# A change to a kernel

A Trainium2 kernel in raw Bass. Each change is traced through the code before it is run; then its result is given, and at the end why.

## The inputs

From the reference program:

~~~python
D_MODEL = 2048
BATCH = 1
SEQ = 256
DEPTH = 1
DEC_BATCH = 8
DEC_SEQ = 4
PAST_LEN = 256
PAGE_SIZE = 128
GDN_HEADS = 8
GDN_DK = 128
GDN_DV = 128
GDN_CONV = 4
GDN_CHUNK = 64
GDN_QK_W = GDN_HEADS * GDN_DK
GDN_V_W = GDN_HEADS * GDN_DV
DSA_HEADS = 8
DSA_KV_HEADS = 2
DSA_HEAD_DIM = 128
IDX_HEADS = 8
IDX_DIM = 64
IDX_SCALE = IDX_HEADS ** -0.5 * IDX_DIM ** -0.5
DSA_TOPK = 256
Q_BLOCK = 128
ROPE_THETA = 500000.0
ROPE_FRACTION = 4
D_FF = 5632
FFN_CONV = 3
NORM_EPS = 1e-6
kernel_name = "hybrid_gdn_dsa_convffn_decode_step"
~~~

The reference program's inputs, by name, type and shape:

~~~text
x_prompt: float32 [1, 256, 2048]
x_sample: float32 [8, 4, 2048]
c_prompt: float32 [1, 2048]
c_sample: float32 [8, 2048]
cache_k: float32 [1, 20, 128, 2, 128]
cache_v: float32 [1, 20, 128, 2, 128]
cache_idx_k: float32 [1, 20, 128, 64]
page_table: int32 [8, 2]
state_gdn: float32 [1, 8, 8, 128, 128]
state_gdn_conv: float32 [1, 8, 3, 3072]
state_ffn_conv: float32 [1, 8, 2, 11264]
w_ada: float32 [1, 2048, 12288]
b_ada: float32 [1, 12288]
g_norm1: float32 [1, 2048]
w_in: float32 [1, 2048, 10328]
w_gdn_conv: float32 [1, 4, 3072]
a_log: float32 [1, 8]
dt_bias: float32 [1, 8]
g_gdn_norm: float32 [1, 128]
w_gdn_out: float32 [1, 1024, 2048]
w_dsa_out: float32 [1, 1024, 2048]
w_o: float32 [1, 2048, 2048]
g_norm2: float32 [1, 2048]
w_up: float32 [1, 2048, 11264]
w_ffn_conv: float32 [1, 3, 11264]
b_ffn_conv: float32 [1, 11264]
w_down: float32 [1, 5632, 2048]
g_final: float32 [2048]
~~~

## The kernel

This version passes the check below. Parts that the changes do not touch are left out, as marked.

~~~python
from contextlib import ExitStack
import numpy as np
import concourse.bass as bass
from concourse import mybir
P = 128
D_MODEL, SEQ, DB, TS = 2048, 256, 8, 4
PAGE, PAST, NPOOL = 128, 256, 20
H, DK, CONV = 8, 128, 4
QH, KV, HD = 8, 2, 128
IH, ID = 8, 64
D_FF, FCONV = 5632, 3
ROPE_THETA, EPS = 500000.0, 1e-6
# ... lines 13 to 26 left out
LV = 7
# ... lines 28 to 137 left out
def constants():
# ... lines 139 to 144 left out
    c["lev"] = np.stack([((i >> (l + 1)) == (j >> (l + 1))) & (((i >> l) & 1) == 1) & (((j >> l) & 1) == 0)
                         for l in range(LV)], 1).astype(f)
# ... lines 147 to 189 left out
CONST_SIZE = {"ident": P, "ones": P, "folds": TB * NCP, "eps": 1, "one": 1, "neg": P, "lev": LV * P, "neg_s": P, "lev_s": 2 * P, "pnm": NS, "maskb": DB * NS,
# ... lines 191 to 194 left out
def decoder_step(nc, A, O):
# ... lines 196 to 199 left out
    with ctx:
# ... lines 201 to 220 left out
        lev = cv["lev"].rearrange("p (l i) -> p l i", l=LV)
# ... lines 222 to 301 left out
        kt_c = jp.take("kt_c", [P, DB, KV, L_S])
        p_tm = jp.take("p_tm", [P, 2, DB, P])
        sc_p = jp.take("sc_p", [P, P + SEQ])
        wk_p = Place(jp.at - 4 * (P + SEQ) - 4 * 2 * DB * P).take("wk_p", [P, P + SEQ])
        assert jp.at <= z_at
        zp = Place(z_at)
        sm_a = zp.take("sm_a", [H, N])
        sm_b = zp.take("sm_b", [H, N])
        sm_t = zp.take("sm_t", [H, 2, N])
        rel = zp.take("rel", [P, 4, SEQ])
        assert zp.at <= dsa_at
        tp = Place(tail_at)
        v_c = tp.take("v_c", [P, DB, PAST // PAGE, KV * HD])
        iqm = tp.take("iqm", [P, 2, DB // 2, IH // 2, NS])
        np_ = Place(rows_at)
        sq = np_.take("sq", [P, 2, N])
        ht_at = np_.at
        hs = Place(ht_at).take("hs", [P, KT, NS])
        np_.at += 4 * HB * N
        hf = np_.take("hf", [P, HB, SEQ])
        amul = np_.take("amul", [P, KT, NC])
        c_f = np_.take("c_f", [P, KT, NCP])
        gp = Place(ring_at + 2 * 4 * KS * CT * P)
        bt = gp.take("bt", [P, 2, 4, P])
        tt = gp.take("tt", [P, 8, P])
        dec = Place(gp.at).take("dec", [P, 4, P])
        x_p = gp.take("x_p", [P, 4, P])
        kend = gp.take("kend", [P, 4, P])
        nv = gp.take("nv", [P, 4, P])
        assert gp.at <= rest_at
        sq_ = Place(rest_at)
        sqp = sq_.take("sqp", [P, 2 * H, SEQ])
        sqs = sq_.take("sqs", [P, 2 * H, NS])
        assert sq_.at <= qkv_at
        gq = Place(tail_at)
        st = gq.take("st", [P, 2, DB, P])
        rows_q = Place(gq.at).take("rows_q", [H, 4, H, NS])
        kmask = gq.take("kmask", [P, DB, P])
        qkd = gq.take("qkd", [P, 4, P])
        o_t = gq.take("o_t", [P, 4, P])
        u_t = gq.take("u_t", [P, 2, P])
        st_p = gq.take("st_p", [P, 2, P])
        st_fin = gq.take("st_fin", [P, 2, P])
        r_1 = gq.take("r_1", [P, 2, P])
        gs = Place(dead_at)
        kqv = gs.take("kqv", [P, 3, P])
        e_s = Place(gs.at).take("e_s", [P, P])
        x_s = gs.take("x_s", [P, P])
        qkd_s = gs.take("qkd_s", [P, P])
        bt_s = gs.take("bt_s", [P, 2, P])
        tt_s = gs.take("tt_s", [P, 2, P])
        nv_s = gs.take("nv_s", [P, P])
        ks_c = gs.take("ks_c", [P, 2, P])
        r_s = gs.take("r_s", [P, P])
        u_s = gs.take("u_s", [P, P])
        o_s = gs.take("o_s", [P, P])
        junk = gs.take("junk", [P, P])
        assert gs.at <= dead_end, (gs.at, dead_end)
        NT = 2 * H + 2
        sm = Place(small_at)
        tb = sm.take("tb", [P, 8, NT])
        ln_t = sm.take("ln_t", [P, 2, NT])
        ik_t = sm.take("ik_t", [P, NT])
        fb = sm.take("fb", [P, 2, DB])
        eend = sm.take("eend", [P, H * DB + 2 * H])
        em = sm.take("em", [H, 2, H])
        ssq = sm.take("ssq", [P, 4])
        rsq = sm.take("rsq", [P, 4])
        ssq_s = sm.take("ssq_s", [P, 1])
# ... lines 371 to 376 stand in the diff
        rows_m = rows[:, 1:3, 0:SEQ]
        mix = Place(qkv_at + 2 * H * N * 4).take("mix_hi", [P, KT, N], f32r)
        fa = Place(qkv_at)
        act_hi = fa.take("act_hi", [P, 4 * FC, N], f32r)
        act_lo = fa.take("act_lo", [P, 4 * FC, N], f32r)
        assert fa.at <= dsa_at
        fp = Place(dsa_at)
        y_g = fp.take("y_g", [P, CT, N])
        y_v = fp.take("y_v", [P, CT, N])
        ftl = fp.take("ftl", [P, 2 * FT, HI_F])
        fpt = fp.take("fpt", [P, 2 * FT, FCONV - 1])
        assert fp.at <= rows_at
        fh = Place(np_.at)
        hcx = fh.take("hcx", [P, 2 * FT, NS])
        htmp = Place(ht_at).take("htmp", [P, 2 * FT, DB])
        for q_ in (pl, gq, tp, fh):
            assert q_.at <= nc.sbuf_usable_end, (q_.at, nc.sbuf_usable_end)
        bank = [ctx.enter_context(nc.psum_tensor(f"bank{i}", [P, 512], f32)) for i in range(8)]
        def sem(name):
            return ctx.enter_context(nc.semaphore(name))
        raw_in = [sem(f"raw_in{i}") for i in range(RAW)]
        raw_free = [sem(f"raw_free{i}") for i in range(RAW)]
        hi_ready = sem("hi_ready")
        lo_ready, lo_dve = sem("lo_ready"), sem("lo_dve")
        ring_free = sem("ring_free")
        cond_cp = sem("cond_cp")
        cond_done = sem("cond_done")
        grp_free = [sem(f"grp_free{i}") for i in range(4)]
        c_in = sem("c_in")
        const_in, x_in, out_done = sem("const_in"), sem("x_in"), sem("out_done")
        x_back = [sem("x_back0"), sem("x_back1")]
        c_ready = sem("c_ready")
        sq_ready, sq_used, ssq_ready, rs_ready = sem("sq_ready"), sem("sq_used"), sem("ssq_ready"), sem("rs_ready")
        xr_ready, sq_sum = sem("xr_ready"), sem("sq_sum")
        x_in2 = sem("x_in2")
        h_t, h_hi_ready, h_lo_ready = sem("h_t"), sem("h_hi_ready"), sem("h_lo_ready")
        hs_t, hs_hi, hs_lo = sem("hs_t"), sem("hs_hi"), sem("hs_lo")
        conv_w, conv_y, conv_used, conv_z = sem("conv_w"), sem("conv_y"), sem("conv_used"), sem("conv_z")
        small_done = sem("small_done")
        row_dve, row_act = sem("row_dve"), sem("row_act")
        G = {n: sem("gdn_" + n) for n in (
            "pe rq tr sq ssq ln rowm e dec kend nv t bt xs us s1c r1 o rs on ot og oh ol spout").split()}
        Q = {n: sem("quad_" + n) for n in "pe kqv e dec nv t bt xs ksc r us o rs on up og oh ol".split()}
        sin, sout = [sem("quad_sin0"), sem("quad_sin1")], [sem("quad_sout0"), sem("quad_sout1")]
        g_steps = ["bc", "kt", "vt"] + [f"{n}{l}" for l in range(LV) for n in ("x", "dt")] + ["u0", "s1", "ks", "u1", "s2"]
        g_pe = lambda u, what: len(g_steps) * u + g_steps.index(what) + 1
        q_steps = ["kt", "vt", "x0", "dt0", "x1", "dt1", "kss", "", "", "", "kt2", "u", "oc", "ss"] + 7 * [""] + ["ot"]
        q_pe = lambda s, what, n=0: len(q_steps) * s + q_steps.index(what) + 1 + n
        ada_free, pd_done, mix_part, mix_cast = sem("ada_free"), sem("pd_done"), sem("mix_part"), sem("mix_cast")
        X = {n: sem("dsa_" + n) for n in (
            "load raw rot rotd v l8 iwt iwd sw idx rel acc iqm sidx srel ssc newk ikl kvl vt vtd clr qm "
            "s m p pn pt ptm pts o on ot end outd").split()}
        g_sig, mix_done = sem("g_sig"), sem("mix_done")
        x_done = sem("x_done")
        tap_done, tap_used, y_done, sil_done = sem("tap_done"), sem("tap_used"), sem("y_done"), sem("sil_done")
        act_done, act_hi_done, act_ready, down_done = sem("act_done"), sem("act_hi_done"), sem("act_ready"), sem("down_done")
        hist_in, hist_z = sem("hist_in"), sem("hist_z")
        y_ready = sem("y_ready")
        used = [0] * 4
        gbase = {}
        for name, groups, sets in (("ada1", KT // CT, 2), ("in", N_IN, 2), ("go", KT // CT, 4), ("wo", KT // CT, 3),
                                   ("up0", 16, 2), ("dn0", 8, 2), ("up1", 16, 2), ("dn1", 8, 2), ("up2", 12, 2), ("dn2", 8, 2)):
            gbase[name] = list(used)
            for s_ in range(sets):
                used[s_] += (groups - s_ + sets - 1) // sets
        def grp(name, sets, g, i=0, per=0):
            return g % sets, gbase[name][g % sets] + g // sets + i * (per // sets)
        stretches, uses = [], [0] * RAW
        for first, end, size in ((0, BASE["in"], RAW), (BASE["in"], BASE["ada2"], RAW_I), (BASE["mix"], BASE["go"], RAW_M), (BASE["go"], NSLOTS, RAW)):
# ... lines 446 to 592 left out
        def _(act):
# ... lines 594 to 681 left out
            def first_norms():
# ... lines 683 to 685 left out
                A_(tb[:, T_N, :], ln_t[:, 0, :], ACT.Exp, scale=0.5)
                A_(ik_t[:, :], ln_t[:, 0, :], ACT.Exp, scale=-1.0)
                A_(tb[:, T_C, :], ln_t[:, 1, :], ACT.Exp, scale=-0.5).then_inc(G["ln"], 1)
# ... lines 689 to 839 left out
            def pair_norm(u):
                act.wait_ge(G["o"], u + 1)
                unused = [r_1[:, 0, :], r_1[:, 1, :], st_p[:, 0, :], st_p[:, 1, :]]
                for ch in range(4):
                    A_(unused[ch], o_t[:, ch, :], ACT.Square, scale=t_p(T_C, u, ch), accum_out=ssq[:, ch:ch + 1])
# ... lines 845 to 853 left out
            def pair_act(u, k):
# ... lines 855 to 857 left out
                if k in range(2, 2 + 2 * LV, 2):
                    l = (k - 2) // 2
                    act.wait_ge(G["pe"], g_pe(u, f"x{l}"))
                    if l == 0:
                        act.wait_ge(G["bt"], LV * u + 2)
                    A_(x_p[:, :, :].rearrange("p c n -> p (c n)"), bank[3][:, :], ACT.Copy).then_inc(G["xs"], 1)
# ... lines 864 to 873 left out
            def quad_act(s, k):
# ... lines 875 to 880 left out
                if k in (2, 4):
                    act.wait_ge(Q["pe"], q_pe(s, f"x{k // 2 - 1}"))
                    A_(x_s[:, :], bank[7][:, 2 * P:3 * P], ACT.Copy).then_inc(Q["xs"], 1)
# ... lines 884 to 1031 left out
        def _(dve):
            V = nc.vector
            T_, S_, STT, CP = V.tensor_tensor, V.tensor_scalar, V.scalar_tensor_tensor, V.tensor_copy
# ... lines 1035 to 1044 left out
            def cond_bias(m):
# ... lines 1046 to 1048 left out
                T_(halves(ada), bank[2 * (m % 2) + 1][:, 0:CT * 2 * NCP].rearrange("p (c q n) -> p q c n", c=CT, q=2)[:, :, :, 0:NC],
                   vec[:, V_BADA:V_BADA + 2 * KT].rearrange("p (q k) -> p q k", q=2)[:, :, k:k + CT].unsqueeze(3).to_broadcast([P, 2, CT, NC]),
                   ALU.add).then_inc(grp_free[m % 2], 1)
                dve.drain()
                STT(amul[:, k:k + CT, :], ada[:, KT + k:KT + k + CT, :], 1.0, vec[:, V_G1 + k:V_G1 + k + CT].unsqueeze(2).to_broadcast([P, CT, NC]),
                    ALU.add, ALU.mult).then_inc(h_t, 1)
            def add_squares(q):
                t = 4 * q
                dve.wait_ge(sq_ready, q + 1)
                T_(sq1[:, t:t + 2, :], sq1[:, t:t + 2, :], sq1[:, t + 2:t + 4, :], ALU.add)
                dve.drain()
                T_(sq1[:, t, :], sq1[:, t, :], sq1[:, t + 1, :], ALU.add).then_inc(sq_sum, 1)
# ... lines 1061 to 1070 left out
            def samples(b):
# ... lines 1072 to 1075 left out
                T_(tb4(hs[:, k, :]), tb4(hs[:, k, :]), of_b(ada[:, k, 1:NC]), ALU.add).then_inc(hs_t, 1)
# ... lines 1077 to 1112 left out
            def scale_shift(n, sub):
                gcol = V_G1 if n == 0 else V_G2
                g_b = vec[:, gcol:gcol + KT].unsqueeze(2).to_broadcast([P, KT, NC])
                STT(amul[:, :, :], ada[:, (3 * sub + 1) * KT:(3 * sub + 2) * KT, :], 1.0, g_b, ALU.add, ALU.mult)
# ... lines 1117 to 1124 left out
                T_(tb_(hs[:, :, :]), tb_(hs[:, :, :]), of_b(ada[:, 3 * sub * KT:(3 * sub + 1) * KT, 1:NC]), ALU.add).then_inc(hs_t, 1)
                for k in range(KT):
                    dve.wait_ge(h_lo_ready, n * KT + k + 1)
                    STT(hf[:, k % HB, :], x[:, k, 0:SEQ], amul[:, k, 0:1], bank[7][:, 0:SEQ], ALU.mult, ALU.mult).then_inc(h_t, 1)
# ... lines 1129 to 1145 left out
            def sin_part(n):
# ... lines 1147 to 1152 left out
                for t_, c in tiles:
                    T_(t_, t_, bank[4 + c][:, 0:N], ALU.add)
                dve.drain()
                dve.sem_inc(X["rotd"], 1)
            def rows_part():
                dve.wait_ge(row_act, 1)
                STT(sm_t[:, 1, :], sm_t[:, 0, :], 0.0, sm_a[:, :], ALU.max, ALU.add)
                S_(sm_b[:, :], sm_b[:, :], 1.0, None, ALU.add)
                dve.drain()
                V.memset(sm_t[:, 0, :], 1.0)
                S_(sm_t[:, 1, :], sm_t[:, 1, :], heads_v[:, 0:1], -1.0, ALU.mult, ALU.mult)
                V.reciprocal(rows[:, 1, :], sm_b[:, :])
                dve.drain()
                for c in range(2):
                    V.tensor_tensor_scan(rows[:, 0, c * P:(c + 1) * P], sm_t[:, 0, 0:P], sm_t[:, 1, c * P:(c + 1) * P], 0.0,
                                         ALU.mult, ALU.add)
                CP(rows[:, 0, SEQ:SEQ + DB], sm_t[:, 1, SEQ:SEQ + DB])
                for t in range(1, TS):
                    dve.drain()
                    o_ = SEQ + t * DB
                    T_(rows[:, 0, o_:o_ + DB], rows[:, 0, o_ - DB:o_], sm_t[:, 1, o_:o_ + DB], ALU.add)
                dve.drain()
                for c in range(2):
                    S_(rows[:, 3, c * P:(c + 1) * P], rows[:, 0, c * P:(c + 1) * P], rows[:, 0, (c + 1) * P - 1:(c + 1) * P], None, ALU.subtract)
                T_(rows[:, 3, SEQ:].rearrange("p (t b) -> p t b", b=DB), rows[:, 0, SEQ:].rearrange("p (t b) -> p t b", b=DB),
                   rows[:, 0, N - DB:N].unsqueeze(1).to_broadcast([H, TS, DB]), ALU.subtract).then_inc(row_dve, 1)
            def accumulate(m):
# ... lines 1180 to 1183 left out
                if h_ == 0:
                    S_(out_, in_, w_, None, ALU.mult)
                else:
                    STT(out_, in_, w_, out_, ALU.mult, ALU.add)
# ... lines 1188 to 1214 left out
            def prompt_bias():
                T_(wk_p[:, :], wk_p[:, :], sc_p[:, :], ALU.not_equal)
                dve.drain()
                S_(sc_p[:, 0:P], causal[:, 0, 0:P], 0.0, None, ALU.is_gt)
                S_(sc_p[:, P:], causal[:, 1, :], 0.0, None, ALU.is_gt)
# ... lines 1220 to 1222 left out
                S_(bias_p[:, :], wk_p[:, :], BIG, -BIG, ALU.mult, ALU.add)
                dve.drain()
            def sample_bias():
# ... lines 1226 to 1234 left out
                S_(s_, causal_s, 0.0, None, ALU.is_gt)
# ... lines 1236 to 1238 left out
                S_(bias_s[:, :], w_, BIG, -BIG, ALU.mult, ALU.add)
# ... lines 1240 to 1246 left out
            def scores_part(u):
                dve.wait_ge(X["s"], u + 1)
                if u < KV:
                    T_(s_s[:, :], bank[4][:, 0:L_S], bias_s[:, :], ALU.add)
# ... lines 1251 to 1253 left out
                    S_(stat[:, 0, 2:3], stat[:, 2, 2:3], -(HD ** -0.5), None, ALU.mult)
# ... lines 1255 to 1262 left out
                T_(s_p[:, :], bank[4][:, 0:P + SEQ], bias_p[:, :], ALU.add)
# ... lines 1264 to 1267 left out
                S_(stat[:, 0, 0:2], stat[:, 2, 0:2], -(HD ** -0.5), None, ALU.mult)
# ... lines 1269 to 1279 left out
            def out_part(u):
                dve.wait_ge(X["o"], u + 1)
                if u < KV:
                    V.reciprocal(stat[:, 3, 2:3], stat[:, 1, 2:3])
                    dve.drain()
                    S_(o_n[:, 0, :], bank[6][:, 0:P], stat[:, 3, 2:3], None, ALU.mult)
                else:
                    V.reciprocal(stat[:, 3, 0:2], stat[:, 1, 0:2])
                    dve.drain()
                    for c in range(2):
                        S_(o_n[:, c, :], bank[6][:, c * P:(c + 1) * P], stat[:, 3, c:c + 1], None, ALU.mult)
# ... lines 1291 to 1303 left out
                    CP(do_r[:, h, 0:SEQ], bank[7][:, 0:SEQ])
                    dve.drain()
                    T_(do_r[:, LO_TILE[h], 0:SEQ], bank[7][:, 0:SEQ], do_r[:, h, 0:SEQ].bitcast(f32), ALU.subtract)
                dve.drain()
                dve.sem_inc(X["end"], 1)
            def history():
                dve.wait_ge(const_in, 80)
                h0, h1, h2 = (ccx[:, :, m * DB:(m + 1) * DB] for m in range(CONV - 1))
                wq = lambda w_: vec[:, V_WC + w_ * QKV_T:V_WC + (w_ + 1) * QKV_T].unsqueeze(2).to_broadcast([P, QKV_T, DB])
                T_(h0, h0, wq(0), ALU.mult)
                T_(ctmp[:, :, :], h1, wq(1), ALU.mult)
                dve.drain()
                T_(h0, h0, ctmp[:, :, :], ALU.add)
                T_(h1, h1, wq(0), ALU.mult)
                dve.drain()
                T_(ctmp[:, :, :], h2, wq(2), ALU.mult)
                dve.drain()
                T_(h0, h0, ctmp[:, :, :], ALU.add)
                dve.drain()
                T_(ctmp[:, :, :], h2, wq(1), ALU.mult)
                T_(h2, h2, wq(0), ALU.mult)
                dve.drain()
                T_(h1, h1, ctmp[:, :, :], ALU.add)
                dve.drain()
            def conv_taps(n):
                bs, _ = grp("in", 2, n)
                g = n - N_QKV
                t, y = 2 * g, cy[:, g % 2, :, :]
                w_of = lambda c, w_: vec[:, t + c + V_WC + w_ * QKV_T:t + c + V_WC + w_ * QKV_T + 1]
                dve.wait_ge(conv_w, g + 1)
                for c in range(CT):
                    STT(y[:, c, SEQ:], bank[2 * bs + c][:, SEQ:N], w_of(c, 3), ccx[:, t + c, :], ALU.mult, ALU.add)
                for m in range(1, CONV):
                    for c in range(CT):
                        STT(y[:, c, m:SEQ], bank[2 * bs + c][:, 0:SEQ - m], w_of(c, 3 - m), y[:, c, m:SEQ], ALU.mult, ALU.add)
                    if m == 1:
                        dve.drain()
                    for c in range(CT):
                        STT(y[:, c, SEQ + m * DB:], bank[2 * bs + c][:, SEQ:N - m * DB], w_of(c, 3 - m), y[:, c, SEQ + m * DB:],
                            ALU.mult, ALU.add)
                    dve.drain()
                dve.sem_inc(grp_free[bs], 1)
                dve.sem_inc(conv_y, 1)
            def sample_rows():
                dve.wait_ge(row_act, 2)
                for m in range(4):
                    T_(rows_q[:, m, :, :], rows[:, m, SEQ:].unsqueeze(1).to_broadcast([H, H, NS]),
                       sel[0:H, :].unsqueeze(2).to_broadcast([H, H, NS]), ALU.mult)
                for c in range(2):
                    S_(em[:, c, :], sel[0:H, :], rows[:, 2, c * P + P - 1:c * P + P], None, ALU.mult)
                dve.drain()
                dve.sem_inc(G["rq"], 1)
            def head_rows(u):
                for hh in range(2):
                    last = S_(rows_m[:, hh, :], rows[:, 0, 0:SEQ], sel[0:H, 2 * u + hh:2 * u + hh + 1], None, ALU.mult)
                last.then_inc(G["rowm"], 1)
            def first_tables():
                dve.wait_ge(G["tr"], 1)
                CP(tb[:, 0:4, :].rearrange("p m n -> p (m n)"), bank[6][:, 0:4 * NT])
                CP(eend[:, :], bank[6][:, P:P + H * DB + 2 * H])
                CP(rows[:, 3, 0:SEQ], rows_q[:, 0, :, :].rearrange("p h n -> p (h n)"))
                dve.drain()
                head_rows(0)
                S_(tb[:, T_NE, :], tb[:, T_E, :], -1.0, None, ALU.mult)
                for s in range(2):
                    S_(fb[:, s, :], cv["bcol"], t_q(T_F, s), None, ALU.mult)
                dve.drain()
            def last_tables():
                dve.wait_ge(G["ln"], 1)
# ... lines 1373 to 1378 stand in the diff
            T_(lhs8[:, :, :], sm_iw[:, SEQ:].unsqueeze(1).to_broadcast([IH, IH, NS]),
               sel[0:IH, :].unsqueeze(2).to_broadcast([IH, IH, NS]), ALU.mult)
            dve.drain()
            dve.sem_inc(X["l8"], 1)
            V.memset(vtok_s[:, :], 0.0)
            V.memset(pn_t[:, :], 0.0)
            V.memset(ccx[:, :, HI_S:], 0.0)
            dve.drain()
            dve.sem_inc(X["clr"], 1)
            dve.sem_inc(conv_z, 1)
            sin_part(0)
            cos_part(1)
            rows_part()
            sin_part(1)
            cos_part(2)
            dve.wait_ge(X["iwd"], 1)
            for hg in range(2):
                S_(wsel[:, hg, :].rearrange("p (h n) -> p h n", h=hg_), cv["tsel"].unsqueeze(1).to_broadcast([P, hg_, NS]),
                   iwc[:, hg:hg + 1], None, ALU.mult)
            sin_part(2)
            cos_part(3)
            accumulate(0)
            accumulate(1)
            sin_part(3)
            for m in range(2, IH):
                accumulate(m)
            for m in range(KV):
                CP(kt_c[:, :, m, PAST:L_S], dsa[:, QH + m, SEQ:].rearrange("p (t b) -> p b t", b=DB))
            dve.drain()
            dve.sem_inc(X["newk"], 1)
            accumulate(IH)
            accumulate(IH + 1)
            dve.wait_ge(X["sw"], 32)
            for u in range(2):
                pr = slice(ID * u, ID * (u + 1))
                CP(ik_c[pr, :, PAST:L_S], ikk[pr, SEQ:].rearrange("p (t q u) -> p q u t", q=DB // 2, u=2)[:, :, u, :])
                iqm_half(u)
                accumulate(IH + 2 + 2 * u)
                accumulate(IH + 3 + 2 * u)
            dve.drain()
            dve.sem_inc(X["iqm"], 1)
            accumulate(2 * IH - 2)
            accumulate(2 * IH - 1)
            cos_part(5)
            T_(sc_p[:, 0:P], sc_p[:, 0:P], causal[:, 0, 0:P], ALU.min)
            T_(sc_p[:, P:], sc_p[:, P:], causal[:, 1, :], ALU.min)
            dve.drain()
            prompt_rounds(0, 2)
            sin_part(5)
            prompt_rounds(2, 4)
            cos_part(6)
            prompt_rounds(4, 6)
            sin_part(6)
            prompt_rounds(6, TOPK_P // 8)
            cos_part(7)
            dve.wait_ge(X["ssc"], 1)
            T_(sc_s[:, :], bank[6][:, 0:L_S], causal_s, ALU.min)
            dve.drain()
            prompt_bias()
            sin_part(7)
            sample_rounds(0, 2)
            cos_part(8)
            sample_rounds(2, 5)
            sin_part(8)
            sample_rounds(5, TOPK_P // 8)
            sample_bias()
            mask_q(0)
            for n in range(U_0, N_IN + 1):
                u = n - U_0
# ... lines 1448 to 1473 left out
            def mix_copy(g):
                wait_fill(dve, A_LAST[g])
                if g >= TB and g % TB == 0:
                    dve.wait_ge(cond_done, KT // CT + g // TB)
                q = 32 * (g % TB)
                CP(cond_t[q:q + 2 * NCP, :], bank[2][0:2 * NCP, 0:CT * P]).then_inc(cond_cp, 1)
            def mix_bias(g):
                t = 2 * KT + CT * TB * g
                qc = lambda a: a.rearrange("p (q c) n -> p q c n", c=CT)
                dve.wait_ge(cond_done, KT // CT + g + 1)
                T_(qc(ada[:, t:t + CT * TB, :]),
                   bank[7][:, TURN_COL:TURN_COL + CT * TB * NCP].rearrange("p (c q n) -> p q c n", c=CT, q=TB)[:, :, :, 0:NC],
                   qc(vec[:, V_BADA + t:V_BADA + t + CT * TB].unsqueeze(2).to_broadcast([P, CT * TB, NC])), ALU.add).then_inc(ada_free, 1)
            def gated_sparse(j):
                what, m, _ = D_GROUPS[D_LAST[j]]
                if what != "ds":
                    return
                wait_fill(dve, j)
                dve.wait_ge(g_sig, m + 1)
                for c in range(CT):
                    last = T_(pd[:, CT * m + c, :], bank[c][:, 0:N], pd[:, CT * m + c, :], ALU.mult)
                last.then_inc(pd_done, 1)
            def pair_scale(u):
                dve.wait_ge(G["rs"], u + 1)
                for ch in range(4):
                    S_(o_t[:, ch, :], o_t[:, ch, :], rsq[:, ch:ch + 1], t_p(T_C, u, ch), ALU.mult, ALU.mult)
                dve.drain()
                dve.sem_inc(G["on"], 1)
            def pair_gate(u):
                dve.wait_ge(G["ot"], u + 1)
                for hh in range(2):
                    h = 2 * u + hh
                    last = STT(z[:, h, 0:SEQ], bank[5][:, hh * SEQ:(hh + 1) * SEQ], vec[:, V_GN:V_GN + 1], z[:, h, 0:SEQ], ALU.mult, ALU.mult)
                last.then_inc(G["og"], 1)
            def pair_lo(u):
                dve.wait_ge(G["oh"], u + 1)
                T_(og[:, H + 2 * u:H + 2 * u + 2, 0:SEQ], z[:, 2 * u:2 * u + 2, 0:SEQ],
                   og[:, 2 * u:2 * u + 2, 0:SEQ].bitcast(f32), ALU.subtract).then_inc(G["ol"], 1)
            ch4 = lambda a: a.rearrange("p (c n) -> p c n", c=4)
            def level_mask(l):
                T_(bt[:, l % 2, :, :], ch4(bank[6][:, :]), lev[:, l, :].unsqueeze(1).to_broadcast([P, 4, P]), ALU.mult).then_inc(G["bt"], 1)
            def pair_dve(u, k):
                if k == 0:
                    dve.wait_ge(G["pe"], g_pe(u, "bc"))
                    for ch in range(4):
                        last = STT(dec[:, ch, :], bank[3][:, ch * P:(ch + 1) * P], t_p(T_GC, u, ch), cv["neg"], ALU.subtract, ALU.min)
                    last.then_inc(G["e"], 1)
                    dve.wait_ge(G["pe"], g_pe(u, "kt"))
                    for ch in range(4):
                        last = S_(kend[:, ch, :], bank[4][:, ch * P:(ch + 1) * P], t_p(T_F, u, ch), None, ALU.mult)
                    last.then_inc(G["kend"], 1)
                    d0 = tb[:, T_D, 0:2 * H].rearrange("p (c h) -> p h c", c=2)[:, 2 * u:2 * u + 2, :]
                    for m in range(2):
                        last = T_(tt[:, 4 * m:4 * m + 4, :].rearrange("p (h c) n -> p h c n", h=2),
                                  ident.unsqueeze(1).unsqueeze(1).to_broadcast([P, 2, 2, P]),
                                  d0.unsqueeze(3).to_broadcast([P, 2, 2, P]), ALU.mult)
                    last.then_inc(G["t"], 1)
                    dve.wait_ge(G["dec"], u + 1)
                    T_(bank[6][:, :], bank[6][:, :], dec[:, :, :].rearrange("p c n -> p (c n)"), ALU.mult)
                    dve.drain()
                    level_mask(0)
                if k == 1:
                    dve.wait_ge(G["pe"], g_pe(u, "vt"))
                    for ch in range(4):
                        last = S_(nv[:, ch, :], bank[4][:, ch * P:(ch + 1) * P], t_p(T_N, u, ch), None, ALU.mult)
                    last.then_inc(G["nv"], 1)
                    T_(qkd[:, :, :].rearrange("p c n -> p (c n)"), bank[5][:, :], dec[:, :, :].rearrange("p c n -> p (c n)"), ALU.mult)
                    level_mask(1)
                if k in range(4, 2 * LV, 2):
                    dve.wait_ge(G["pe"], g_pe(u, f"x{k // 2 - 2}"))
# ... lines 1544 to 1551 stand in the diff
                if k == 4 and u + 1 < NPAIR:
                    head_rows(u + 1)
                if k == 17:
                    dve.wait_ge(G["pe"], g_pe(u, "s1"))
                    CP(st_p[:, :, :].rearrange("p h n -> p (h n)"), bank[3][:, 0:2 * P]).then_inc(G["s1c"], 1)
                    for hh in range(2):
                        CP(o_t[:, 2 * hh, :], bank[4][:, 2 * hh * P:(2 * hh + 1) * P])
                if k == 18:
                    dve.wait_ge(G["pe"], g_pe(u, "ks"))
                    for hh in range(2):
                        last = STT(r_1[:, hh, :], bank[5][:, hh * P:(hh + 1) * P], t_p(T_NE, u, 2 * hh + 1), nv[:, 2 * hh + 1, :],
                                   ALU.mult, ALU.add)
                    last.then_inc(G["r1"], 1)
                    for hh in range(2):
                        S_(o_t[:, 2 * hh + 1, :], bank[5][:, (2 + hh) * P:(3 + hh) * P], t_p(T_E, u, 2 * hh + 1), None, ALU.mult)
                if k == 20:
                    dve.wait_ge(G["pe"], g_pe(u, "s2"))
                    if u:
                        dve.wait_ge(G["spout"], 16 * u)
                    for hh in range(2):
                        h = 2 * u + hh
                        STT(st_fin[:, hh, :], st_p[:, hh, :], eend[:, H * DB + H + h:H * DB + H + h + 1],
                            bank[3][:, (2 + hh) * P:(3 + hh) * P], ALU.mult, ALU.add)
                        last = T_(o_t[:, 2 * hh + 1, :], o_t[:, 2 * hh + 1, :], bank[4][:, (2 * hh + 1) * P:(2 * hh + 2) * P], ALU.add)
                    last.then_inc(G["o"], 1)
                if u and k == 5:
                    pair_scale(u - 1)
                if u and k == 15:
                    pair_gate(u - 1)
                if u and k == 18:
                    pair_lo(u - 1)
            def quad_dve(s, k):
                col = lambda m: bank[7][:, m * P:(m + 1) * P]
                if k == 0:
                    dve.wait_ge(Q["pe"], q_pe(s, "kt"))
                    STT(e_s[:, :], col(0), t_q(T_GC, s), cv["neg_s"], ALU.subtract, ALU.min).then_inc(Q["e"], 1)
                    for m in range(2):
                        last = S_(tt_s[:, m, :], ident, t_q(T_D, s), None, ALU.mult)
                    last.then_inc(Q["t"], 1)
                    T_(kmask[:, :, :], col(3).unsqueeze(1).to_broadcast([P, DB, P]), fb[:, s, :].unsqueeze(2).to_broadcast([P, DB, P]), ALU.mult)
                    dve.wait_ge(Q["dec"], s + 1)
                    T_(col(1), col(1), e_s[:, :], ALU.mult)
                    T_(qkd_s[:, :], col(2), e_s[:, :], ALU.mult)
                    dve.drain()
                    T_(bt_s[:, :, :], col(1).unsqueeze(1).to_broadcast([P, 2, P]), lev_s, ALU.mult).then_inc(Q["bt"], 1)
                if k == 1:
                    dve.wait_ge(Q["pe"], q_pe(s, "vt"))
                    S_(nv_s[:, :], col(0), t_q(T_N, s), None, ALU.mult).then_inc(Q["nv"], 1)
                if k == 3:
                    dve.wait_ge(Q["pe"], q_pe(s, "dt0"))
                    tv = tt_s[:, :, :].rearrange("p m n -> p (m n)")
                    T_(tv, tv, bank[7][:, 0:2 * P], ALU.subtract).then_inc(Q["t"], 1)
                if k == 5:
                    dve.wait_ge(Q["pe"], q_pe(s, "dt1"))
                    T_(tt_s[:, 0, :], tt_s[:, 0, :], col(0), ALU.subtract).then_inc(Q["t"], 1)
                if k == 9:
                    dve.wait_ge(Q["pe"], q_pe(s, "kss", 3))
                    CP(ks_c[:, :, :].rearrange("p m n -> p (m n)"), bank[7][:, 0:2 * P]).then_inc(Q["ksc"], 1)
                if k == 10:
                    dve.wait_ge(Q["pe"], q_pe(s, "kt2"))
                    S_(o_s[:, :], col(3), t_q(T_E, s), None, ALU.mult)
                    STT(r_s[:, :], col(2), t_q(T_NE, s), nv_s[:, :], ALU.mult, ALU.add).then_inc(Q["r"], 1)
                if k == 12:
                    dve.wait_ge(Q["pe"], q_pe(s, "oc"))
                    T_(o_s[:, :], o_s[:, :], col(1), ALU.add).then_inc(Q["o"], 1)
                if k == 14:
                    dve.wait_ge(Q["rs"], s + 1)
                    S_(o_s[:, :], o_s[:, :], rsq_s[:, :], t_q(T_C, s), ALU.mult, ALU.mult).then_inc(Q["on"], 1)
                if 13 <= k < 21:
                    m = k - 13
# ... lines 1622 to 1624 left out
                    for b in range(4):
                        sb = st[:, hq % 2, 4 * (m % 2) + b, :]
                        e_at = (4 * s + hq) * DB + 4 * (m % 2) + b
                        last = STT(sb, sb, eend[:, e_at:e_at + 1], col(b), ALU.mult, ALU.add)
                    last.then_inc(Q["up"], 1)
                if k == 21:
                    dve.wait_ge(Q["pe"], q_pe(s, "ot"))
                    zs = z[:, 4 * s:4 * s + 4, SEQ:]
                    STT(zs, col(0).rearrange("p (h n) -> p h n", h=4), vec[:, V_GN:V_GN + 1], zs, ALU.mult, ALU.mult).then_inc(Q["og"], 1)
# ... lines 1634 to 1667 left out
            for m in range(KT // CT):
# ... lines 1669 to 1673 left out
                for c in range(CT):
                    last = T_(bank[2 * bs + c][:, 0:N], bank[2 * bs + c][:, 0:N], pd[:, CT * m + c, :], ALU.add)
# ... lines 1676 to 1682 left out
            def residual(bs, t, gate_tile):
                tb = lambda a: a.rearrange("p (t b) -> p t b", b=DB)
                for c in range(CT):
                    xt, gt = row(x[:, ds(t + c, 1), :]), row(ada[:, ds(gate_tile + (t + c), 1), :])
                    STT(xt[:, 0:SEQ], bank[2 * bs + c][:, 0:SEQ], gt[:, 0:1], xt[:, 0:SEQ], ALU.mult, ALU.add)
                for c in range(CT):
                    gt, ps = row(ada[:, ds(gate_tile + (t + c), 1), :]), bank[2 * bs + c][:, SEQ:N]
                    T_(tb(ps), tb(ps), gt[:, 1:NC].unsqueeze(1).to_broadcast([P, TS, DB]), ALU.mult)
                dve.drain()
                for c in range(CT):
                    xt = row(x[:, ds(t + c, 1), :])
                    T_(xt[:, SEQ:], xt[:, SEQ:], bank[2 * bs + c][:, SEQ:N], ALU.add)
# ... lines 1695 to 1702 left out
            T_(h_old, h_old, htmp[:, :, :], ALU.add)
# ... lines 1704 to 1716 left out
            def taps(name, g, y, t, n_tap, i, per):
# ... lines 1718 to 1722 left out
                for c in range(CT):
                    STT(y[:, c, SEQ:], ps(c)[:, SEQ:N], w_of(c, 2), row(hcx[:, ds(t + c, 1), :]), ALU.mult, ALU.add)
                for c in range(CT):
                    STT(y[:, c, 1:SEQ], ps(c)[:, 0:SEQ - 1], w_of(c, 1), y[:, c, 1:SEQ], ALU.mult, ALU.add)
                dve.drain()
                for c in range(CT):
                    STT(y[:, c, SEQ + DB:], ps(c)[:, SEQ:N - DB], w_of(c, 1), y[:, c, SEQ + DB:], ALU.mult, ALU.add)
                for c in range(CT):
                    STT(y[:, c, 2:SEQ], ps(c)[:, 0:SEQ - 2], w_of(c, 0), y[:, c, 2:SEQ], ALU.mult, ALU.add)
                dve.drain()
                for c in range(CT):
                    STT(y[:, c, SEQ + 2 * DB:], ps(c)[:, SEQ:N - 2 * DB], w_of(c, 0), y[:, c, SEQ + 2 * DB:], ALU.mult, ALU.add)
                dve.drain()
                dve.sem_inc(grp_free[bs], 1)
            def up_pair(name, half, first, i):
# ... lines 1738 to 1745 left out
                for c in range(CT):
                    last = STT(bank[6 + c][:, 0:N], y_v[:, c, :], vec[:, ds(t + (c + FT + V_BF), 1)], bank[4 + c][:, 0:N], ALU.add, ALU.mult)
# ... lines 1748 to 1765 left out
            with dve.Fori(0, KT // 2) as i:
                for s_ in range(2):
                    k = i * 2 + s_
                    xt = row(x[:, ds(k, 1), :])
                    last = STT(xt, xt, vec[:, ds(k + V_GF, 1)], bank[7][:, 0:N], ALU.mult, ALU.mult)
# ... lines 1771 to 1773 left out
        def _(pe):
# ... lines 1775 to 2053 left out
            def quad_read(s, k):
                return {0: (Q["bt"], s + 1), 1: (Q["nv"], s + 1), 2: (Q["xs"], 2 * s + 1), 3: (Q["t"], 3 * s + 2), 4: (Q["xs"], 2 * s + 2),
# ... lines 2056 to 2060 left out
                if g:
                    pe.wait_ge(ada_free, g)
                for c in range(CT):
                    last = MM(bank[7][:, TURN_COL + c * TB * NCP:TURN_COL + (c + 1) * TB * NCP], cond_t[:, c * P:(c + 1) * P],
                              cv["folds"], start=True, stop=True)
                last.then_inc(cond_done, 1)
            dh, dl = (lambda k: do_r[:, k, :]), (lambda k: do_r[:, LO_TILE[k], :])
            def fill(j, done):
                kind, i = KIND[j]
                if kind == "A":
                    g, s_ = divmod(i, KT // KS)
                    if s_ == 0:
                        pe.wait_ge(cond_cp, 2 * KT // CT + g + 2)
                    cond_slot("mix", bank[2], j, s_)
                else:
                    n, s_ = D_SLOTS[i]
                    what, m, size = D_GROUPS[n]
                    if i == 0:
                        bs, cnt = grp("in", 2, N_IN - 1)
                        pe.wait_ge(grp_free[bs], cnt + 2)
                    elif s_ == 0:
                        before, m0, _ = D_GROUPS[n - 1]
                        if before == "ds":
                            pe.wait_ge(pd_done, m0 + 1)
                        else:
                            pe.wait_ge(g_sig, m0 + 1 + (KT // CT if before == "gg" else 0))
                    a_hi, a_lo = (dh, dl) if what == "ds" else (hh, hl)
                    slot("mix", j, lambda k: a_hi(s_ * KS + k), lambda k: a_lo(s_ * KS + k), (bank[0], bank[1]), s_ == 0, s_ == size - 1)
                if j in TURN_AT:
                    fill_turn(TURN_AT[j], done)
            blk = lambda n, ch: bank[n][:, ch * P:(ch + 1) * P]
            def pair_back(u):
                pe.wait_ge(G["on"], u + 1)
                for ch in range(4):
                    ins = tr(blk(5, ch), o_t[:, ch, :], P)
                ins.then_inc(G["ot"], 1)
            def pair_pe(u, k):
                part = lambda t, ch: qkv[:, t + 2 * u + ch // 2, (ch % 2) * P:(ch % 2 + 1) * P]
                if k == 0:
                    pe.wait_ge(G["rowm"], u + 1)
                    if u:
                        pe.wait_ge(G["o"], u)
                    else:
                        bs, cnt = grp("in", 2, N_IN - 2)
                        pe.wait_ge(grp_free[bs], cnt + 2)
                    for h_ in range(2):
                        ins = MM(bank[3][:, h_ * SEQ:(h_ + 1) * SEQ], ones[0:H, :], rows_m[:, h_, :], start=True, stop=True)
                    ins.then_inc(G["pe"], 1)
                    for ch in range(4):
                        MM(blk(6, ch), part(H, ch), part(H, ch), start=True, stop=True)
                        MM(blk(5, ch), part(H, ch), part(0, ch), start=True, stop=True)
                    for ch in range(4):
                        ins = tr(blk(4, ch), part(H, ch), P)
                    ins.then_inc(G["pe"], 1)
                if k == 1:
                    pe.wait_ge(G["kend"], u + 1)
                    for ch in range(4):
                        ins = tr(blk(4, ch), part(2 * H, ch), P)
                    ins.then_inc(G["pe"], 1)
                if k in range(2, 2 + 2 * LV, 2):
                    l = (k - 2) // 2
                    pe.wait_ge(G["t"], (LV + 1) * u + l + 1)
                    pe.wait_ge(G["bt"], LV * u + l + 1)
                    for ch in range(4):
                        ins = MM(blk(3, ch), bt[:, l % 2, ch, :], tt[:, 4 + ch, :], start=True, stop=True)
                    ins.then_inc(G["pe"], 1)
                if k in range(3, 3 + 2 * LV, 2):
                    l = (k - 3) // 2
                    pe.wait_ge(G["xs"], LV * u + l + 1)
                    if l == 0:
# ... lines 2131 to 2137 stand in the diff
                if u and k == 15:
                    pair_back(u - 1)
                if k == 16:
                    pe.wait_ge(G["t"], (LV + 1) * (u + 1))
                    pe.wait_ge(G["nv"], u + 1)
                    for h_ in range(2):
                        ins = MM(blk(6, h_), tt[:, 2 * h_, :], nv[:, 2 * h_, :], start=True, stop=True)
                    ins.then_inc(G["pe"], 1)
                if k == 17:
                    pe.wait_ge(G["us"], 2 * u + 1)
                    for h_ in range(2):
                        MM(blk(3, h_), kend[:, 2 * h_, :], u_t[:, h_, :], start=True, stop=True)
                    for h_ in range(2):
                        ins = MM(blk(4, 2 * h_), qkd[:, 2 * h_, :], u_t[:, h_, :], start=True, stop=True)
                    ins.then_inc(G["pe"], 1)
                if k == 18:
                    pe.wait_ge(G["s1c"], u + 1)
                    if u:
                        pe.wait_ge(G["og"], u)
                    for h_ in range(2):
                        MM(blk(5, h_), part(H, 2 * h_ + 1), st_p[:, h_, :], start=True, stop=True)
                    for h_ in range(2):
                        ins = MM(blk(5, 2 + h_), part(0, 2 * h_ + 1), st_p[:, h_, :], start=True, stop=True)
                    ins.then_inc(G["pe"], 1)
                if k == 19:
                    pe.wait_ge(G["r1"], u + 1)
                    for h_ in range(2):
                        ins = MM(blk(6, 2 + h_), tt[:, 2 * h_ + 1, :], r_1[:, h_, :], start=True, stop=True)
                    ins.then_inc(G["pe"], 1)
                if k == 20:
                    pe.wait_ge(G["us"], 2 * u + 2)
                    for h_ in range(2):
                        MM(blk(3, 2 + h_), kend[:, 2 * h_ + 1, :], u_t[:, h_, :], start=True, stop=True)
                        ins = MM(blk(4, 2 * h_ + 1), qkd[:, 2 * h_ + 1, :], u_t[:, h_, :], start=True, stop=True)
                    ins.then_inc(G["pe"], 1)
            def quad_pe(s, k):
                v2 = lambda a, b: a.rearrange("p m (t b) -> p m t b", b=DB)[:, :, :, b]
                if k == 0:
                    pe.wait_ge(Q["kqv"], s + 1)
                    pe.wait_ge(G["rowm"], 1)
                    if s:
                        pe.wait_ge(Q["og"], s)
                    else:
                        pe.wait_ge(G["ln"], 1)
                    MM(blk(7, 0), ones[0:H, :], gc_q(s), start=True, stop=True)
                    MM(bank[7][:, P:3 * P].rearrange("p (m n) -> p m n", m=2), kqv[:, 0, :], kqv[:, 0:2, :], start=True, stop=True)
                    tr(blk(7, 3), kqv[:, 0, :], P).then_inc(Q["pe"], 1)
                if k == 1:
                    pe.wait_ge(Q["bt"], s + 1)
                    tr(blk(7, 0), kqv[:, 2, :], P).then_inc(Q["pe"], 1)
                if k in (2, 4):
                    l = k // 2 - 1
                    pe.wait_ge(Q["t"], 3 * s + l + 1)
                    pe.wait_ge(Q["nv"], s + 1)
                    MM(blk(7, 2), bt_s[:, l, :], tt_s[:, 1, :], start=True, stop=True).then_inc(Q["pe"], 1)
                if k == 3:
                    pe.wait_ge(Q["xs"], 2 * s + 1)
                    MM(blk(7, 0), x_s[:, :], tt_s[:, 0, :], start=True, stop=True)
                    MM(blk(7, 1), tt_s[:, 0, :], x_s[:, :], start=True, stop=True).then_inc(Q["pe"], 1)
                if k == 5:
                    pe.wait_ge(Q["xs"], 2 * s + 2)
                    MM(blk(7, 0), x_s[:, :], tt_s[:, 0, :], start=True, stop=True).then_inc(Q["pe"], 1)
                if 6 <= k < 10:
                    pe.wait_ge(Q["t"], 3 * s + 3)
                    hq = k - 6
                    pe.wait_ge(sin[hq % 2], 16 * (4 * s + 1 + hq // 2))
                    cols = slice(NS * hq, NS * (hq + 1))
                    for b in range(DB):
                        ins = MM(v2(bank[7][:, 0:2 * P].rearrange("p (m n) -> p m n", m=2)[:, :, cols], b), st[:, hq % 2, b, :],
                                 v2(kqv[:, 0:2, cols], b), start=True, stop=True)
# ... lines 2208 to 2297 left out
    I = {k: np.asarray(v) for k, v in inputs.items()}
# ... lines 2299 to 2377 left out
~~~

## The check

Each version is built for the chip and then run in the instruction-level simulator with its race detector on. The run must end, and the outputs must be finite and agree with the reference within bounds. A version can fail by a data race, a semaphore race, a deadlock, NaN or inf, wrong values, a read of memory that it has not written, or a refusal by the build. The simulator fills memory that was never written with NaN and refuses most reads of bytes that still belong to an earlier tile. The race detector takes semaphore waits and drains, with what follows from them, as order. Queue order serves between TensorE's matmuls and transposes, except in the row-tile case below; on another engine it does not order a compute instruction's write after an earlier compute instruction's read, whatever the distance. It also counts as data races, when nothing orders them, two engines on one PSUM bank and 32-partition quadrant, reads included; two matmuls from different row tiles of one tiling mode into one bank and quadrant; and two Pool instructions in which different Q7 cores both read or both write the same 16 partitions, the cores being counted from each operand's start partition. A wait on an engine's compute instruction covers its earlier compute instructions. Most reads of SBUF or PSUM bytes last written under another tensor's name are refused, padding included.

## Change 1, to the kernel above

~~~diff
--- before.py
+++ after.py
@@ -371,6 +371,7 @@
         rsq_s = sm.take("rsq_s", [P, 1])
         assert sm.at <= rows_at
         T_GC, T_B, T_E, T_F, T_N, T_C, T_D, T_NE = range(8)
+        T_ND = T_B
         t_q = lambda q, s: tb[:, q, 2 * H + s:2 * H + s + 1]
         t_p = lambda q, u, ch: tb[:, q, (ch % 2) * H + 2 * u + ch // 2:(ch % 2) * H + 2 * u + ch // 2 + 1]
         gc_q = lambda s: rows[:, 3, 0:2 * P].rearrange("p (q n) -> p q n", q=2)[:, s, :]
@@ -1373,6 +1374,8 @@
                 T_(tb[:, T_D, :], ik_t[:, :], tb[:, T_B, :], ALU.mult)
                 S_(tb[:, T_C, :], tb[:, T_C, :], DK ** -0.5, None, ALU.mult)
                 dve.drain()
+                S_(tb[:, T_ND, :], tb[:, T_D, :], -1.0, None, ALU.mult)
+                dve.drain()
             dve.wait_ge(const_in, 64)
             cos_part(0)
             dve.sem_inc(small_done, 1)
@@ -1544,8 +1547,11 @@
                     level_mask(k // 2)
                 if k in range(3, 3 + 2 * LV, 2):
                     l = (k - 3) // 2
+                    if l == 0:
+                        for ch in range(4):
+                            STT(tt[:, 4 + ch, :], bank[3][:, ch * P:(ch + 1) * P], t_p(T_ND, u, ch), tt[:, 4 + ch, :], ALU.mult, ALU.add)
                     dve.wait_ge(G["pe"], g_pe(u, f"dt{l}"))
-                    for m in range(2 if l < LV - 1 else 1):
+                    for m in range(2 if 0 < l < LV - 1 else 1):
                         tv = tt[:, 4 * m:4 * m + 4, :].rearrange("p c n -> p (c n)")
                         last = T_(tv, tv, bank[4 + m][:, :], ALU.subtract)
                     last.then_inc(G["t"], 1)
@@ -2131,7 +2137,7 @@
                         pe.wait_ge(G["bt"], LV * u + 2)
                     for ch in range(4):
                         ins = MM(blk(4, ch), x_p[:, ch, :], tt[:, ch, :], start=True, stop=True)
-                    if l < LV - 1:
+                    if 0 < l < LV - 1:
                         for ch in range(4):
                             ins = MM(blk(5, ch), tt[:, ch, :], x_p[:, ch, :], start=True, stop=True)
                     ins.then_inc(G["pe"], 1)
~~~

### Trace

1. The hunks, in order.
- Hunk 1: `T_ND = T_B` gives slot 1 of `tb` [P, 8, NT] a second name.
- Hunk 2: in `last_tables`, VectorE writes `-tb[:, T_D, :]` into `tb[:, T_ND, :]`, then drains.
- Hunk 3: in `pair_dve` at k = 3 (l = 0), four new `STT` read `bank[3]`, `t_p(T_ND, u, ch)` and `tt[:, 4 + ch, :]` and write `tt[:, 4 + ch, :]`. They stand before the wait on `dt0`. The subtract loop runs m = 0 only for l = 0.
- Hunk 4: in `pair_pe` at l = 0, the four matmuls into `blk(5, ch)` go. The `G["pe"]` increment moves to the last `blk(4, ch)` matmul.

2. Hunk 2, ordering. `T_(tb[:, T_D, :], ik_t[:, :], tb[:, T_B, :], ALU.mult)` reads slot 1 and writes slot 6, and a `dve.drain()` follows. The new write of slot 1 and read of slot 6 come after that drain, and a second drain precedes later readers. `first_tables` fills `tb[:, 0:4, :]` earlier under the same name. No printed line reads `T_B` again; readers in left-out lines cannot be judged.

3. Arithmetic at level 0. At k = 0 both halves of `tt` are `ident * d0`, a diagonal D with `T_D` per partition. The removed matmul formed `tt[:, ch, :].T @ x_p` = D·x, and VectorE set `tt[4+ch] -= D·x`. `x_p` is a copy of `bank[3]`. The new line forms `bank[3] * (-d) + tt[4+ch]`, the same value. The column of `t_p` is `(ch % 2) * H + 2 * u + ch // 2`; `d0` uses c·H + 2u + h with ch = 2h + c, which agrees. One PSUM tensor input, an SBUF pointer scalar and an SBUF second input are legal on VectorE.

4. Semaphore counts. `g_steps` has 3 + 14 + 5 = 22 entries. For u = 0: `x0` = 4, `dt0` = 5, `x1` = 6. TensorE still increments once at k = 3, now on the `blk(4, 3)` matmul. `G["t"]` still rises once at k = 0 and once per level, 8 per pair. m counts: l = 0 gives 1, l = 1..5 give 2, l = 6 gives 1, which matches the matmuls of hunk 4. No count can stall.

5. Has TensorE written `bank[3]` before the new `STT` reads it? The `x0` matmuls `MM(blk(3, ch), bt[:, l % 2, ch, :], tt[:, 4 + ch, :], ...)` increment `G["pe"]` to 4 (u = 0), 26 (u = 1). VectorE's printed waits before k = 3 are `bc` (1), `kt` (2), `G["dec"]` and `vt` (3). At k = 2 no printed branch applies: `range(4, 2 * LV, 2)` starts at 4. The wait for `dt0` (5) comes after the four `STT`. So no printed wait in `pair_dve` covers `x0`. The driver loop in lines 1634 to 1667 is left out and may interleave `quad_dve` steps.

6. Could an interleaved wait close it? `quad_dve` at k = 1 waits `Q["pe"]` for `vt`, at k = 3 for `dt0` of the quad. A wait on TensorE's later instruction would cover `x0` only if it stood before `pair_dve(u, 3)` and after `pair_pe(u, 2)` in their queues; `quad_dve` has no branch at k = 2. The printed lines show no such cover. The `STT` therefore reads `bank[3]` unordered with TensorE's write of it, and writes `tt[:, 4 + ch, :]` unordered with the `x0` matmul's read of it as moving operand.

7. ScalarE on the same bank. `pair_act` at k = 2 waits `x0` and then runs `A_(x_p..., bank[3][:, :], ACT.Copy).then_inc(G["xs"], 1)`, all 128 partitions. VectorE never waits on `G["xs"]` directly; it learns of it only through `dt0`, since TensorE waits `G["xs"] >= LV * u + l + 1` first. That wait is behind the `STT`. ScalarE waits for `G["bt"] >= LV * u + 2`, from `level_mask(1)` at k = 1, which is before the `STT` and does not cover it. The Trainium skill, "PSUM — Partial Sum Buffer", states that two engines on one bank and quadrant collide, reads against reads included. Even a cover for `x0` alone would leave this pair open.

8. After the read. The next writer of `bank[3]` is `x1`, which waits `G["t"] >= 8u + 2`. That increment sits on the m = 0 subtract, after the `STT` on VectorE, so it covers both the bank read and the `tt[4:8]` write. With the removed matmuls, the `qkd` read of `bank[5]` at k = 1 stays covered by `G["bt"] >= LV * u + 2`, which TensorE still waits on at l = 0.

9. Weighing. Build, counts and arithmetic hold. The new `STT` at u = 0, k = 3 is unordered on printed lines against the `x0` write of `bank[3]`, against the `x0` read of `tt[:, 4:8, :]`, and against ScalarE's read of the same bank. Wrong values could follow only later, at the output. The race detector should report a data race on `bank[3]` or `tt` in the first pair.

Verdict before the run: it fails with a data race (chance of passing: 5 in 100).

### Result

The version failed with a data race.

~~~text
PsumBankConflict: PSUM bank conflict (core 0): DVE READ(bank3) and the earlier Activation READ(bank3) both use PSUM bank 3, partitions 0-31, and nothing orders them: the earlier instruction is Activation instruction #655 and engine DVE is only synchronized with Activation instructions through #654.
Prior Instruction I-4183 : ACT Activation wait:S[gdn_bt]>=23 out=[dt.float32@x_p_127_set:[[512, 128], [1, 512]]] in=[dt.float32@bank3_set:[[512, 128], [1, 512]], 0, 1, 0] func=ActivationFunctionType.Copy  update:S[gdn_xs]++1
Current Instruction I-7842 : DVE TensorScalarPtr out=[dt.float32@tt_125_set+512:[[1024, 128], [1, 128]]] in=[dt.float32@bank3_set:[[512, 128], [1, 128]], dt.float32@tb_153_set+24:[[144, 128], [1, 1]], dt.float32@tt_125_set+512:[[1024, 128], [1, 128]]] op0=AluOpType.mult reverse0=False op1=AluOpType.add reverse1=False apply_transpose=False is_tensor_scalar_addr=False is_scalar_tensor_tensor=True is_tensor_tensor_scan=False negate_second_output=False 
~~~

## Trying a fix

Step 7 found this: "Activation READ(bank3)", `gdn_bt`>=23, is the `x_p` copy at `LV * u + 2` with u = 3. The DVE line is the new `STT` for ch 0, since `tb` +24 is `T_ND` slot 18 plus column 6. It needs that copy's `G["xs"]`, LV * u + 1.

~~~diff
--- before.py
+++ after.py
@@ -1549,4 +1549,5 @@
                     l = (k - 3) // 2
                     if l == 0:
+                        dve.wait_ge(G["xs"], LV * u + 1)
                         for ch in range(4):
                             STT(tt[:, 4 + ch, :], bank[3][:, ch * P:(ch + 1) * P], t_p(T_ND, u, ch), tt[:, 4 + ch, :], ALU.mult, ALU.add)
~~~

ScalarE waits `x0` before the copy, so the new wait orders the `STT` after the copy, the `x0` write of `bank[3]` and its read of `tt`. The copy needs only `x0` and `G["bt"]` from k = 1, and `dt0` already needed the copy, so no cycle arises. Each pair adds LV to `G["xs"]`. A left-out reader of slot `T_B` remains a small risk. Chance of passing: 91 in 100.

The patched version passed the check.

The run confirms that the wait cures the fault and hides no second one that the check sees; it was not run on a chip. All hunks stay. Given up is the overlap of the `STT` with ScalarE's copy, which the bank rule forbids anyway. Moving the four `STT` below the wait on `dt0` would also serve, but they could then no longer overlap the `dt0` matmuls. No hunk was tested alone.

## Why change 1 failed

The deciding rule comes from the Trainium skill, "PSUM — Partial Sum Buffer": two engines on one bank and 32-partition quadrant collide, reads against reads included. Before the change, VectorE's `dec` read of `bank[3]` preceded the copy through `G["bt"]`, and its next read waited for `s1`. On a chip the harm comes when the two reads overlap: that page reports status 1004 and wrong data for colliding readers.

The trace in hindsight. Step 7 decided it, naming the ScalarE and VectorE reads of `bank[3]`.

Step 9 is false in "in the first pair": the report falls at u = 3, since 7·3 + 2 = 23.

Steps 5 and 6 rested on the left-out driver lines, as did step 7's "only through `dt0`". The silence for u = 0 to 2 makes a cover there likely, so step 6's flat "therefore" claims too much. The message does not name the unordered `x0` write and `tt` read of step 6; if they were open at u = 3, the added wait closes them too.

The patched version keeps every hunk and passes. That settles, for the check, step 2's doubt about left-out readers of `T_B` and step 3's arithmetic.

To carry over. When a change adds a VectorE read of a PSUM bank that ScalarE also evacuates, check on every trip, including the last, that the new read is ordered after the TensorE write it needs, and that it and any read by ScalarE of the same bank and quadrant are ordered one way or the other. Either order of the two reads will do.
